# A change to a kernel

A Trainium2 kernel in Tile. Each change is traced through the code before it is run; then its result is given, and at the end why.

## The inputs

From the reference program:

~~~python
D_MODEL = 1024
BATCH = 1
SEQ = 1024
DEPTH = 1
MLA_HEADS = 8
QK_NOPE = 64
QK_ROPE = 32
V_HEAD = 64
Q_LORA = 256
KV_LORA = 128
ROPE_THETA = 10000.0
Q_BLOCK = 128
MLA_WIDTH = MLA_HEADS * V_HEAD
RWKV_HEADS = 8
RWKV_HEAD = 64
RWKV_WIDTH = RWKV_HEADS * RWKV_HEAD
DECAY_LORA = 64
A_LORA = 64
GATE_LORA = 128
GN_EPS = 64e-5
N_BRANCHES = 2
MIX_WIDTH = MLA_WIDTH + RWKV_WIDTH
FFN_HIDDEN = 2816
CONV_WIDTH = 3
NORM_EPS = 1e-6
MLA_COLS = Q_LORA + KV_LORA + QK_ROPE
RWKV_COLS = 3 * RWKV_WIDTH + A_LORA + 2 * DECAY_LORA + 2 * GATE_LORA
GATE_COLS = N_BRANCHES * D_MODEL
IN_COLS = MLA_COLS + RWKV_COLS + GATE_COLS
N_MIXERS = 4
D_FF = 4 * D_MODEL
RMS_EPS = 1e-6
CONV_KERNEL = 31
SHORT_CONV = 3
FOX_HEADS = 16
FOX_HEAD_DIM = D_MODEL // FOX_HEADS
GLA_HEADS = 4
GLA_DK = D_MODEL // 2
GLA_DV = D_MODEL
GLA_DK_HEAD = GLA_DK // GLA_HEADS
GLA_DV_HEAD = GLA_DV // GLA_HEADS
GLA_GATE_RANK = 16
GLA_TAU = 16.0
GLA_CHUNK = 64
_drawn_inputs = setup_inputs
def setup_inputs(seed=0):
    out = dict(first_inputs(seed))
    for name, value in second_inputs(seed + 1).items():
        if name != "x":
            out[name + "_2"] = value
    return out
def setup_inputs(seed=0):
    import zlib
    import numpy as np
    out = dict(_drawn_inputs(seed))
    spreads = {}
    factors = {'b_gate': 3.178,
     'q_a_norm_g': 8.0,
     'kv_a_norm_g': 8.0,
     'qn_norm_g': 8.0,
     'qr_norm_g': 8.0,
     'kn_norm_g': 8.0,
     'kr_norm_g': 8.0,
     'w2': 64.0,
     'a0': 14.144,
     'ln_x_b': 30.069,
     'ffn_conv_b': 19.98,
     'a_b_in_2': 67.212,
     'a_conv_b_2': 59.531,
     'a_ln_b_2': 86.914,
     'a_b_out_2': 60.801,
     'a2': 3.703,
     'k_k': 24.317,
     'k_a': 8.0,
     'r_k': 4.833,
     'ln_x_g': 8.0,
     'norm_ffn_g': 5.502,
     'mix_norm_2': 26.4,
     'mlp_norm_2': 3.738,
     'a_ln_g_2': 32.294}
    for name, (base, spread) in spreads.items():
        noise = np.random.default_rng([zlib.crc32(name.encode()), seed]).standard_normal(out[name].shape)
        drawn = base * np.exp(spread * noise) if base else spread * noise
        out[name] = __import__('jax').numpy.asarray(drawn.astype(out[name].dtype))
    for name, factor in factors.items():
        out[name] = (out[name] * factor).astype(out[name].dtype)
    return out
~~~

## The kernel

This version passes the check below. Parts that the changes do not touch are left out, as marked.

~~~python
import math
from contextlib import contextmanager
from itertools import zip_longest
import numpy as np
import concourse.bass as bass
import concourse.tile as tile
from concourse import mybir
F32 = mybir.dt.float32
F32R = mybir.dt.float32r
BF16 = mybir.dt.bfloat16
I32 = mybir.dt.int32
AF = mybir.ActivationFunctionType
# ... lines 13 to 17 left out
D = 1024
NF = 22
NM = 32
# ... lines 21 to 28 left out
PAR = {}
_n = 0
for _name, _w in [
    ("g_mix", 8), ("g_ffn", 8), ("g_mix2", 8), ("g_mlp", 8), ("b_gate", 16), ("q_a", 2), ("kv_a", 1),
    ("qn", 1), ("kn", 1), ("mup", 16), ("mun", 16), ("a0", 4), ("k_k", 4), ("k_a", 4), ("r_k", 4),
    ("fw", 66), ("fb", 22), ("ab_in", 16), ("cw", 248), ("cb", 8), ("al_g", 8), ("al_b", 8),
# ... lines 35 to 38 left out
CON = {"ident": 0, "trif": 128, "trib": 256, "maskf": 384, "maskb": 512, "bones": 640, "invf": 768, "rev": 784}
NCON = 912
BRO = {"qr": (0, 32), "kr": (32, 32), "lng": (64, 512), "lnb": (576, 512)}
# ... lines 42 to 44 left out
class Builder:
# ... lines 46 to 49 left out
    def pool(self, name, bufs=1, space=None):
        kw = {"name": name, "bufs": bufs, "reuse_waits": "tile"}
        if space is not None:
# ... lines 53 to 56 left out
    def par(self, name, i=0, p0=0, p1=128):
        o, _ = PAR[name]
        return self.par_t[p0:p1, o + i:o + i + 1]
    def con(self, name, w=128):
        o = CON[name]
        return self.con_t[:, o:o + w]
    def act(self, out, in_, func=AF.Copy, scale=1.0, bias=None, accum=None):
        kw = {}
        if bias is not None:
            kw["bias"] = bias
        if accum is not None:
            kw["accum_out"] = accum
        self.nc.scalar.activation(out=out, in_=in_, func=func, scale=scale, **kw)
    def consts(self):
        nc, d = self.nc, self.d
        cp = self.cp
        self.con_t = cp.tile([128, NCON], F32, name="con_t")
        nc.sync.dma_start(out=self.con_t, in_=d["con"])
        self.par_t = cp.tile([128, NPAR], F32, name="par_t")
        nc.sync.dma_start(out=self.par_t, in_=d["par"])
        self.eps = cp.tile([128, 2], F32, name="eps")
        nc.vector.memset(self.eps[:, 0:1], 1e-6)
        nc.vector.memset(self.eps[:, 1:2], 64e-5)
        self.ident = self.con("ident")
        self.ones = cp.tile([128, 128], F32, name="ones")
        nc.vector.memset(self.ones, 1.0 / D)
    def low(self, out, src, hi, pool=False):
        nc = self.nc
        eng = nc.gpsimd if pool else nc.vector
        eng.tensor_tensor(out=out, in0=src, in1=hi.bitcast(F32), op=ALU.subtract)
    def weight(self, src, w=1024, pool=False):
        nc = self.nc
        raw = self.wraw.tile([128, 1024], F32, name="raw", tag="raw")
        nc.sync.dma_start(out=raw[:, :w], in_=src)
# ... lines 91 to 94 left out
    def mm3(self, ps, lh, ll, rh, rl, first, last):
        mm = self.nc.tensor.matmul
        mm(ps, lh, rh, start=first, stop=False)
        mm(ps, lh, rl, start=False, stop=False)
        mm(ps, ll, rh, start=False, stop=last)
    def lin_cm(self, ps, hl, acts, half, k0=0, w0=0):
# ... lines 101 to 105 left out
    def lin_tm(self, ps, hls, acts, i, c0, w):
        n = len(acts)
        half, j = divmod(i, 4)
# ... lines 109 to 114 left out
    def split(self, src, act, g=None, pool=False):
        nc = self.nc
        if g is None:
            self.act(act[:, 0, :], src)
            self.low(act[:, 1, :], src, act[:, 0, :], pool)
        else:
            self.act(act[:, 0, :], src, scale=g)
            nc.vector.scalar_tensor_tensor(out=act[:, 1, :], in0=src, scalar=g, in1=act[:, 0, :].bitcast(F32),
                                           op0=ALU.mult, op1=ALU.subtract)
    def rsqrt(self, tp, v, scale, eps, shape, tag, eng=None, op=ALU.add):
        eng = eng or self.nc.vector
        a, b, r = [tp.tile(shape, F32, name=tag + n, tag=tag + n, bufs=2) for n in "abr"]
        eng.tensor_scalar(out=a, in0=v, scalar1=scale, scalar2=eps, op0=ALU.mult, op1=op)
        i = lambda t: t.bitcast(I32)
        eng.tensor_scalar(out=i(r), in0=i(a), scalar1=-0.5, scalar2=float(0x5F375A86), op0=ALU.mult, op1=ALU.add)
        for _ in range(3):
            eng.tensor_tensor(out=b, in0=r, in1=r, op=ALU.mult)
            eng.tensor_tensor(out=b, in0=b, in1=a, op=ALU.mult)
            eng.tensor_scalar(out=b, in0=b, scalar1=-0.5, scalar2=1.5, op0=ALU.mult, op1=ALU.add)
            eng.tensor_tensor(out=r, in0=r, in1=b, op=ALU.mult)
        return r
    def norm(self, xs, gname, actp, tmp, tag="act", bufs=4):
        nc = self.nc
        acts = [[None, None] for _ in range(8)]
        for half in range(2):
            xn = []
            for j in range(4):
                x = xs(4 * half + j) if callable(xs) else xs[4 * half + j]
                junk = tmp.tile([128, 1024], BF16, name="junk", tag="junk", bufs=1)
                ss = tmp.tile([128, 1], F32, name="ss", tag="ss", bufs=4)
                self.act(junk, x, AF.Square, accum=ss)
                r = self.rsqrt(tmp, ss, 1.0 / D, 1e-6, [128, 1], "nr")
                t = tmp.tile([128, 1056], F32, name="t4", tag="t4", bufs=bufs)[:, :1024]
                nc.vector.tensor_scalar(out=t, in0=x, scalar1=r, scalar2=None, op0=ALU.mult)
                xn.append(t)
            for k in range(8):
                ps = self.ps.tile([128, 512], F32, name="ps", tag="ps")
                for j in range(4):
                    nc.tensor.transpose(ps[:, j * 128:(j + 1) * 128], xn[j][:, k * 128:(k + 1) * 128], self.ident)
                a = actp.tile([128, 2, 512], F32R, name="act", tag=tag)
                self.split(ps, a, self.par(gname, k))
                acts[k][half] = a
        return acts
    def phase_in(self):
        nc, d = self.nc, self.d
        with self.pool("inact", 16) as actp, self.pool("intmp") as tmp, \
# ... lines 161 to 163 left out
            o, _ = PAR["mup"]
            nc.vector.tensor_tensor(out=al, in0=self.par_t[:, o:o + 16], in1=self.par_t[:, o + 16:o + 32], op=ALU.add)
            nc.vector.tensor_scalar(out=al, in0=al, scalar1=-1.0, scalar2=1.0, op0=ALU.mult, op1=ALU.add)
            self.alo = tmp.tile([128, 1024], F32, name="alo")
            with self.pool("whl", 4) as self.whl, self.pool("prep") as tp:
                self.t4 = lambda: tp.tile([128, 1056], F32, name="t4", tag="t4", bufs=6)
                big = []
                def xs(i):
                    if i % 3 == 0:
                        big.append(tp.tile([128, 3072], F32, name="xl", tag="qk", bufs=2))
# ... lines 174 to 178 left out
                for _ in self.in_first(tp):
                    next(work, None)
                for _ in work:
                    pass
            with self.pool("whl", 3) as self.whl, self.pool("strm") as tp:
                self.t4 = lambda: tp.tile([128, 1056], F32, name="t4", tag="t4", bufs=9)
                self.in_streams(tp)
    def in_tile(self, m):
        nc = self.nc
        hl = self.weight(self.d["w_r"][m])
        cp = self.t4()
        nc.gpsimd.memset(cp[:, 0:1], 0.0)
        nc.gpsimd.memset(cp[:, 1025:1026], 0.0)
        for half in range(2):
            ps = self.ps.tile([128, 512], F32, name="ps", tag="ps")
            self.lin_cm(ps, hl, self.acts, half)
            self.act(cp[:, 1 + 512 * half:513 + 512 * half], ps)
        u = self.t4()[:, :1024]
        nc.vector.tensor_scalar(out=u, in0=cp[:, 1:1025], scalar1=self.al[:, m:m + 1], scalar2=None, op0=ALU.mult)
        nc.vector.scalar_tensor_tensor(out=u, in0=cp[:, 0:1024], scalar=self.par("mup", m), in1=u,
                                       op0=ALU.mult, op1=ALU.add)
        nc.vector.scalar_tensor_tensor(out=u, in0=cp[:, 2:1026], scalar=self.par("mun", m), in1=u,
                                       op0=ALU.mult, op1=ALU.add)
# ... lines 202 to 204 left out
    def in_first(self, tp):
        nc, d = self.nc, self.d
        bank = self.bank
        for dr in range(2):
# ... lines 209 to 216 left out
            tri = self.con("trib" if dr else "trif")
            for i in range(8):
# ... lines 219 to 222 left out
                self.act(sg, ps, AF.Sigmoid)
# ... lines 224 to 230 left out
        for dr in range(2):
            u = self.in_tile(14 + dr)
            self.act(u, u, AF.Sigmoid)
# ... lines 234 to 238 left out
    def in_gate(self, m):
        hl = self.weight(self.d["w_g"][m])
        g = self.t4()[:, :1024]
        for half in range(2):
            ps = self.ps.tile([128, 512], F32, name="ps", tag="ps")
            self.lin_cm(ps, hl, self.acts, half)
            self.act(g[:, half * 512:half * 512 + 512], ps, AF.Sigmoid, bias=self.par("b_gate", m))
        self.nc.sync.dma_start(out=self.gates[m], in_=g)
    def in_streams(self, tp):
        rk = self.in_rk(0)
        m = 8
        for p in range(4):
# ... lines 251 to 258 left out
            for _ in range((1, 1, 2, 4)[p]):
# ... lines 260 to 264 left out
    def in_keys(self, tp, p, r, k):
# ... lines 266 to 268 left out
        sel = self.con("bones")[:, 0:128:64]
        hs = lambda t, j: t[:, j * 512:j * 512 + 512]
        t4 = lambda: self.t4()[:, :1024]
        a2 = tp.tile([128, 128], F32, name="a2", tag="a2", bufs=1)
        nc.sync.dma_start(out=a2[64:128], in_=d["a2"][:, p * 128:p * 128 + 128])
        A = t4()
        for j in range(2):
            ps = bank()
            nc.tensor.matmul(ps, a2[64:128], hs(self.alo, j)[64:128], start=True, stop=True)
            self.act(hs(A, j), ps, AF.Sigmoid, bias=self.par("a0", p))
        kk = t4()
        self.act(kk, k, AF.Square, scale=self.par("k_k", p))
        ps = bank()
        for i in range(8):
            nc.tensor.matmul(ps[:, 2 * i:2 * i + 2], kk[:, i * 128:(i + 1) * 128], sel, start=True, stop=True)
        rs = self.rsqrt(tp, ps[:, 0:16], 1.0, 1e-24, [128, 16], "kr", op=ALU.max)
        for j in range(2):
            ps = bank(4, 128)
            for i in range(4):
                for h in range(2):
                    c = 8 * j + 2 * i + h
                    nc.tensor.matmul(ps[h * 64:h * 64 + 64, i], bc(rs[:, c:c + 1], [128, 64]), self.ident, start=True, stop=True)
            stt(out=hs(kk, j), in0=hs(k, j), scalar=self.par("k_k", p), in1=ps.rearrange("p i t -> p (i t)"),
                op0=ALU.mult, op1=ALU.mult)
        km = t4()
        ts(out=km, in0=A, scalar1=1.0, scalar2=self.par("k_a", p), op0=ALU.subtract, op1=ALU.mult)
        stt(out=km, in0=km, scalar=1.0, in1=k, op0=ALU.add, op1=ALU.mult)
        tt(out=A, in0=kk, in1=A, op=ALU.mult)
        rk = k
        stt(out=rk, in0=r, scalar=self.par("r_k", p), in1=km, op0=ALU.mult, op1=ALU.mult)
        ps = bank()
# ... lines 300 to 303 left out
    def in_pair(self, tp, p, r, kk, bv, km):
# ... lines 305 to 308 left out
        for dr in range(2):
            step = -1 if dr else 1
            aa = tp.tile([128, 16, 64], F32, name="aa", tag="aa", bufs=2)
            for c0 in (0, 8):
                ch = lambda t: t[:, c0 * 64:c0 * 64 + 512].rearrange("p (c t) -> p c t", t=64)
                rows = slice(15 - c0, None if c0 else 7, -1) if dr else slice(c0, c0 + 8)
# ... lines 315 to 391 left out
    def in_merge(self, tp, p):
        nc = self.nc
        dx, dxt = self.dinv[p % 2, 0], self.dinv[p % 2, 1]
        for dr in range(2):
# ... lines 396 to 398 left out
            w1 = tp.tile([128, 16, 32], F32, name="w1", tag="w1")
# ... lines 400 to 424 left out
        for half in range(2):
# ... lines 426 to 478 left out
    def mla_prep(self, tp, cm, half):
# ... lines 480 to 486 left out
        for j, (a, n) in enumerate(parts):
            ss = tp.tile([128, 4], F32, name="ss3", tag="ss3", bufs=2)
# ... lines 489 to 492 left out
            rs = self.rsqrt(tp, ss, 1.0 / n, 1e-6, [128, 4], "cr")
            tt(out=cm[:, :, a:a + n], in0=cm[:, :, a:a + n], in1=bc(rs[:, :, None], [128, 4, n]), op=ALU.mult)
        kr = cm[:, :, 384:416]
        o, _ = BRO["kr"]
# ... lines 497 to 499 left out
        acts = []
# ... lines 501 to 532 left out
        rs = self.rsqrt(tp, qss, 1.0, 1e-6, [128, 4, 8, 3], "qr")
        o, _ = BRO["qr"]
# ... lines 535 to 545 left out
        for h in range(8):
            for j, (t, g) in enumerate(((q, gq), (k, self.par("kn")))):
                ps = pp.tile([128, 512], F32, name="ms", tag="ms")
                for i in range(4):
                    nc.tensor.transpose(ps[0:96, i * 128:(i + 1) * 128], t[:, i, h, :], self.ident)
# ... lines 551 to 555 left out
    def attn_setup(self, ap, heads):
        nc = self.nc
        self.qk = []
        for j in range(min(heads, 2)):
# ... lines 560 to 563 left out
            self.qk.append((qT, kT))
    def attn_load(self, h, ap):
        nc = self.nc
        raw = lambda: ap.tile([128, 512], F32, name="lq", tag="lq", bufs=2)
        for j, t in enumerate(self.qk[h % 2]):
# ... lines 569 to 580 left out
    def attn_sums(self, h, ap, pp):
# ... lines 582 to 586 left out
        for i in range(8):
            qq = slice(i * 128, i * 128 + 128)
            for c in range(2):
# ... lines 590 to 593 left out
                self.act(ps, ps, AF.Exp, bias=nm[:, i, c:c + 1], accum=es[:, i, c:c + 1])
# ... lines 595 to 602 left out
        tt(out=sm, in0=w[:, :, 0], in1=w[:, :, 1], op=ALU.add)
        self.act(sm, sm, AF.Ln)
        tt(out=sm, in0=mn, in1=sm, op=ALU.subtract)
        ps = pp.tile([128, 512], F32, name="as", tag="as", bufs=NAS)
        nc.tensor.transpose(ps[0:8, 0:128], sm, self.ident)
# ... lines 608 to 612 left out
    def attn_out(self, h, v, ap, pp):
# ... lines 614 to 616 left out
        for half in range(2):
# ... lines 618 to 634 left out
            tt(out=ob, in0=acc[0:64, :], in1=ob, op=ALU.add)
            nc.sync.dma_start(out=self.oab[h * 64:h * 64 + 64, c], in_=ob)
    def phase_rwkv(self, units=8, heads=8):
        nc = self.nc
        with self.pool("rw") as rp, self.pool("rt") as tp, self.pool("rps", 1, PSUM) as self.rpp, \
# ... lines 640 to 648 left out
            for g in range(9):
# ... lines 650 to 654 left out
                if g < heads:
                    v[g] = self.attn_load(g, ap)
                    both.append(self.attn_sums(g, ap, pp))
                if 0 < g <= heads:
                    both.append(self.attn_out(g - 1, v[g - 1], ap, pp))
                for _ in zip_longest(*both):
                    pass
    def rw_prep(self, g, rp, tp):
# ... lines 663 to 667 left out
        def load(t, src, q=slice(None)):
            nc.sync.dma_start(out=t[q].rearrange("k d q s t -> k (d q) (s t)"),
                              in_=src[:, :, q, 2 * g:2 * g + 2].rearrange("d q k s t -> k (d q) (s t)"))
# ... lines 671 to 673 left out
        load(bk, self.bkd)
        for h in range(2):
            load(lh[h], self.lhd, hb(h))
# ... lines 677 to 679 left out
        load(tb, self.tbd)
        for i in range(2):
            for dr in range(2):
                mask = self.con("maskb" if dr else "maskf")
# ... lines 684 to 690 left out
            for h in range(2):
                ps = bank(2, 4, 64)
                q = hb(h)
                for dr in range(2):
                    for p in range(4):
                        nc.tensor.transpose(ps[:, dr, p], bk[q, dr, p, i, :], self.ident[q, q])
                self.act(bkt[h][:, i], ps)
        return Z, lh, ab, bkt, tb
    def rw_scan(self, g, tp, Z, lh, ab, bkt, tb):
# ... lines 700 to 711 left out
        for i in range(2):
# ... lines 713 to 727 left out
            if g < 7 or i == 0:
# ... lines 729 to 731 left out
                tt(out=zt, in0=px, in1=zs, op=ALU.add)
# ... lines 733 to 743 left out
    def rw_out(self, od, tiles, g, tp, bank):
# ... lines 745 to 747 left out
        sm = tp.tile([128, 2, 8], F32, name="gs", tag="gs", bufs=2)
        va = tp.tile([128, 2, 8], F32, name="va", tag="va", bufs=2)
        for dr in range(2):
            nc.vector.tensor_reduce(out=sm[:, dr], in_=od[dr], axis=AX.X, op=ALU.add)
# ... lines 752 to 754 left out
            self.act(s2, od[dr], AF.Square)
            nc.vector.tensor_reduce(out=va[:, dr], in_=s2, axis=AX.X, op=ALU.add)
        rs = self.rsqrt(tp, va, 1.0 / 64, 64e-5, [128, 2, 8], "gr", pool)
        for dr in range(2):
            rows = slice(tiles[dr] * 128, tiles[dr] * 128 + 128)
            tt(out=od[dr], in0=od[dr], in1=bc(rs[:, dr, :, None], [128, 8, 64]), op=ALU.mult)
            y = od[dr].rearrange("p h e -> p (h e)")
            o, _ = BRO["lng"]
            tt(out=y, in0=y, in1=self.bro[:, o:o + 512], op=ALU.mult)
            vn = tp.tile([128, 8, 64], F32, name="vn", tag="vn")
            nc.sync.dma_start(out=vn.rearrange("p h e -> p (h e)"), in_=self.vt[rows, :])
            pool.tensor_tensor(out=vn, in0=vn, in1=bc(self.bon[:, tiles[dr], :, None], [128, 8, 64]), op=ALU.mult)
            o, _ = BRO["lnb"]
            tt(out=y, in0=y, in1=self.bro[:, o:o + 512], op=ALU.add)
            tt(out=od[dr], in0=od[dr], in1=vn, op=ALU.add)
            gl = tp.tile([128, 128], F32, name="gl", tag="gl")
            nc.sync.dma_start(out=gl, in_=self.dglo[dr][:, rows])
# ... lines 772 to 774 left out
            if g < 4:
                nc.sync.dma_start(out=self.obt[rows, :], in_=y)
                continue
            ot = tp.tile([128, 512], F32, name="ot", tag="vn")
            nc.sync.dma_start(out=ot, in_=self.obt[rows, :])
            pool.tensor_tensor(out=y, in0=y, in1=ot, op=ALU.add)
            po = bank(4, 128)
            for p in range(4):
                nc.tensor.transpose(po[:, p], y[:, p * 128:p * 128 + 128], self.ident)
            ob = tp.tile([128, 4, 128], F32, name="obs", tag="s2")
# ... lines 785 to 790 stand in the diff
    def wide_tile(self):
        return self.keep.tile([128, 1056], F32, name="t4", tag="t4", bufs=4)
    def half_tile(self):
        return self.ph.tile([128, 512], F32, name="sg", tag="sg", bufs=self.nsg)
    def bank2(self):
        return self.banks.tile([128, 512], F32, name="ps", tag="ps", bufs=8)
# ... lines 797 to 802 stand in the diff
        out = []
        for o in (0, 512):
            hl = self.pair(own)
            self.act(hl[:, 0, :], raw[:, o:o + 512])
            self.low(hl[:, 1, :], raw[:, o:o + 512], hl[:, 0, :], pool)
            out.append(hl)
        return out
    def cols(self, ps, w, acts, k0=0):
        n = len(acts)
        for k in range(n):
            q, o = divmod(k0 + k, 4)
            h, a, c = w[q], acts[k], slice(o * 128, o * 128 + 128)
            self.mm3(ps, h[:, 0, c], h[:, 1, c], a[:, 0, :], a[:, 1, :], k == 0, k == n - 1)
    def rows(self, ps, ws, acts, j, n):
        t = slice(j * 128, j * 128 + 128)
        for k, (a, w) in enumerate(zip(acts, ws)):
# ... lines 819 to 832 stand in the diff
            for j in range(4):
                nc.tensor.transpose(ps[:, j * 128:(j + 1) * 128], xn[j][:, k * 128:(k + 1) * 128], self.ident)
            a = self.pair()
            self.split(ps, a, self.par(gname, k))
            acts.append(a)
        return acts
    def add_rows(self, i, n, ps):
        r = self.R[i][:, n * 512:n * 512 + 512]
        self.nc.vector.tensor_tensor(out=r, in0=ps, in1=r, op=ALU.add)
    def mix(self, half):
        nc, d = self.nc, self.d
        tt = nc.vector.tensor_tensor
        hc = slice(half * 512, half * 512 + 512)
        for i in range(4 * half, 4 * half + 4):
            nc.sync.dma_start(out=self.R[i], in_=d["x"][i * 128:(i + 1) * 128, :])
        oa = []
        for k in range(8):
            src = self.oab if k < 4 else self.obb
            t = self.half_tile()
            nc.sync.dma_start(out=t, in_=src[(k % 4) * 128:(k % 4) * 128 + 128, hc])
            a = self.pair(True)
            self.split(t, a)
            oa.append(a)
        gm = []
        for m in range(8):
            w = self.weight1(d["w_o"][m])
            y = []
            for b in range(2):
                g = self.half_tile()
                nc.sync.dma_start(out=g, in_=self.gates[b * 8 + m][:, hc])
                ps = self.bank2()
                self.cols(ps, w, oa[4 * b:4 * b + 4], 4 * b)
                tt(out=g, in0=ps, in1=g, op=ALU.mult)
                y.append(g)
            nc.gpsimd.tensor_tensor(out=y[0], in0=y[0], in1=y[1], op=ALU.add)
            a = self.pair()
            self.split(y[0], a)
            gm.append(a)
        ps = [[self.bank2() for _ in range(2)] for _ in range(4)]
        for k in range(8):
            w, a = self.weight1(d["w_merge"][k]), gm[k]
            for i in range(4):
                t = slice(i * 128, i * 128 + 128)
                for n in range(2):
                    self.mm3(ps[i][n], a[:, 0, t], a[:, 1, t], w[n][:, 0, :], w[n][:, 1, :], k == 0, k == 7)
# ... lines 878 to 893 stand in the diff
        for j in js:
            wg = self.weight1(d["w_gate"][j])
# ... lines 896 to 959 stand in the diff
        dg = []
        for k in range(n):
            if k % 4 == 0:
                dg.append(self.pair(True))
            for b in range(2):
                i = (k0 + k) * 8 + j
                self.act(dg[-1][:, b, k % 4 * 128:k % 4 * 128 + 128], self.ident, scale=self.cw[:, b, i:i + 1].bitcast(F32))
        for h in range(2):
            hs = self.keep.tile([128, 2, 528], F32R, name="t4", tag="t4", bufs=4)
            o = h * 512 + k0
            self.split(hp[:, o:o + 511 + n], hs[:, :, :511 + n])
            for k in range(n):
                g, w = dg[k // 4], slice(k % 4 * 128, k % 4 * 128 + 128)
                self.mm3(acc[h], g[:, 0, w], g[:, 1, w], hs[:, 0, k:k + 512], hs[:, 1, k:k + 512], k == 0, k == n - 1)
    def conf_conv(self, j, hp, acc, halves):
        nc = self.nc
        np, ne = CONV[j]
        w = lambda k: self.par("cw", k * 8 + j)
        o, n = halves[0] * 512, len(halves) * 512
        t = self.cv[j][:, o:o + n]
        for k in range(np):
            x = hp[:, o + k:o + k + n]
            if k == 0:
                self.act(t, x, AF.Identity, scale=w(0), bias=self.par("cb", j))
            else:
                p = self.ph.tile([128, 1024], F32, name="tap", tag="tap", bufs=2)[:, :n]
                self.act(p, x, scale=w(k))
                nc.gpsimd.tensor_tensor(out=t, in0=p, in1=t, op=ALU.add)
        for h in halves:
            a, c = acc[h], slice(h * 512, h * 512 + 512)
            for k in range(np + ne, TAPS):
                x = hp[:, h * 512 + k:h * 512 + k + 512]
                if k == np:
                    nc.vector.tensor_scalar(out=a, in0=x, scalar1=w(k), scalar2=None, op0=ALU.mult)
                else:
                    nc.vector.scalar_tensor_tensor(out=a, in0=x, scalar=w(k), in1=a, op0=ALU.mult, op1=ALU.add)
            t = self.cv[j][:, c]
            nc.vector.tensor_tensor(out=t, in0=a, in1=t, op=ALU.add)
    def conf_mean(self, j, halves):
        for h in halves:
            self.nc.tensor.matmul(self.mean[h], self.ones, self.cv[j][:, h * 512:h * 512 + 512], start=j == 0, stop=j == 7)
    def conf_normed(self, half):
# ... lines 1002 to 1004 left out
        z, zr = self.bank2(), self.bank2()
        for j in range(8):
            t = self.cv[j][:, c]
            tt(out=t, in0=t, in1=self.mean[half], op=ALU.subtract)
            q = self.half_tile()
            self.act(q, t, AF.Square)
            nc.tensor.matmul(z, self.ones, q, start=j == 0, stop=j == 7)
        v = self.half_tile()
        self.act(v, z)
        pv = self.bank2()
        for i in range(4):
            nc.tensor.matmul(pv[:, i:i + 1], v[:, i * 128:(i + 1) * 128], self.ident[:, 0:1], start=True, stop=True)
        rs = self.rsqrt(self.keep, pv[:, 0:4], 1.0, 1e-6, [128, 4], "lr")
        for i in range(4):
            nc.tensor.transpose(zr[:, i * 128:(i + 1) * 128], bc(rs[:, i:i + 1], [128, 128]), self.ident)
        la = []
        for j in range(8):
            t = self.cv[j][:, c]
            tt(out=t, in0=t, in1=zr, op=ALU.mult)
            self.act(t, t, AF.Silu, scale=self.par("al_g", j), bias=self.par("al_b", j))
            a = self.pair(True)
# ... lines 1026 to 1040 stand in the diff
        self.split(self.par_t[:, o:o + n], self.cw)
        bo = self.pair(True).bitcast(F32)
        nc.sync.dma_start(out=bo, in_=d["a_bo"].to_broadcast([128, 1024]).rearrange("p (a e) -> p a e", a=2))
        for i in range(8):
            r = self.R[i].rearrange("p (a e) -> p a e", a=2)
# ... lines 1046 to 1057 stand in the diff
            if j < 6:
                self.conf_conv(j, hp, acc, (0, 1))
            else:
                self.conf_conv(j, hp, acc, (0,))
                if j == 7:
                    self.conf_mean(7, (0,))
                    ws = [self.weight2(d["a_out"][k], False, k % 2) for k in range(8)]
                    la = self.conf_normed(0)
# ... lines 1066 to 1072 stand in the diff
    def phase(self, name, raw, whl, nsg, npair):
        self.nsg, self.npair = nsg, npair
        with self.pool(name, 1) as self.ph, self.pool("raw", raw) as self.wraw:
            if whl:
                with self.pool("whl", whl) as self.whl:
                    yield
# ... lines 1079 to 1117 stand in the diff
    b = Builder(tc, d)
    with b.pool("cp") as b.cp, b.pool("dr", 1, DRAM) as dp:
        b.consts()
        b.dec = [dp.tile([4, 128, 1024], F32, name=f"dec{i}") for i in range(2)]
        b.vt = dp.tile([1024, 512], F32, name="vt")
        b.vz = dp.tile([16, 2, 64, 2, 4, 64], F32, name="vz")
        b.lhd = dp.tile([2, 4, 128, 16, 128], F32, name="lhd")
        b.bkd = dp.tile([2, 4, 128, 16, 128], F32, name="bkd")
        b.tbd = dp.tile([2, 4, 128, 16, 64], F32, name="tbd")
        b.gates = [dp.tile([128, 1024], F32, name=f"gates{i}") for i in range(16)]
        b.dglo = [dp.tile([128, 1024], F32, name=f"dglo{i}") for i in range(2)]
        b.oab = dp.tile([512, 1024], F32, name="oab")
        b.obb = dp.tile([512, 1024], F32, name="obb")
        b.obt = dp.tile([1024, 512], F32, name="obt")
        b.dmat = dp.tile([2, 128, 32, 32], F32, name="dmat")
        b.doff = dp.tile([2, 2, 2, 32, 16, 32], F32, name="doff")
        b.dinv = dp.tile([2, 2, 128, 32, 32], F32, name="dinv")
        b.qkd = dp.tile([2, 8, 96, 1024], F32, name="qkd")
        b.vd = dp.tile([1024, 512], F32, name="vd")
        with b.pool("early") as ep:
            b.bro = ep.tile([128, NBRO], F32, name="bro")
            tc.nc.sync.dma_start(out=b.bro, in_=d["bro"].to_broadcast([128, NBRO]))
            b.bon = ep.tile([128, 8, 8], F32, name="bon")
            b.pe = ep.tile([128, 2, 16, 4], F32, name="pe")
            b.phase_in()
            b.phase_rwkv()
        with b.pool("res") as res:
            b.R = [res.tile([128, 1024], F32, name=f"R{i}") for i in range(8)]
            b.tail()
def layout(inp):
# ... lines 1148 to 1152 left out
    def rows(w):
        return np.ascontiguousarray(w.reshape(w.shape[0] // 128, 128, w.shape[1]))
    def cols(v):
        return np.ascontiguousarray(v.reshape(-1, 128).T)
# ... lines 1157 to 1163 left out
    par = {n: None for n in PAR}
    for n, src in (("g_mix", "norm_mix_g"), ("g_ffn", "norm_ffn_g"), ("g_mix2", "mix_norm_2"), ("g_mlp", "mlp_norm_2"),
                   ("b_gate", "b_gate"), ("q_a", "q_a_norm_g"), ("kv_a", "kv_a_norm_g"), ("a0", "a0"), ("k_k", "k_k"),
                   ("k_a", "k_a"), ("r_k", "r_k"), ("fb", "ffn_conv_b"), ("ab_in", "a_b_in_2"), ("cb", "a_conv_b_2"),
                   ("al_g", "a_ln_g_2"), ("al_b", "a_ln_b_2")):
        par[n] = cols(L(src))
    one = np.ones(64, np.float32)
    for n, src in (("qn", "qn_norm_g"), ("kn", "kn_norm_g")):
        par[n] = np.concatenate([L(src), one])[:, None]
    mu = rw_order(L("shift_mu"))
    par["mup"], par["mun"] = cols(mu[0]), cols(mu[1])
    par["fw"] = np.concatenate([cols(t) for t in L("ffn_conv_w")], axis=1)
    par["cw"] = np.concatenate([cols(t) for t in L("a_conv_w_2")], axis=1)
    par_a = np.ascontiguousarray(np.concatenate([par[n] for n in PAR], axis=1))
# ... lines 1178 to 1182 left out
    con = np.zeros((128, NCON), np.float32)
    con[:, 0:128] = np.eye(128)
    con[:, 128:256] = np.where(c64 & (s <= t), -EM05, 0.0)
    con[:, 256:384] = np.where(c64 & (s >= t), -EM05, 0.0)
    con[:, 384:512] = np.where(a_cols, s < t, s <= t)
    con[:, 512:640] = np.where(a_cols, s < t, s <= 63 - t)
    con[:, 640:768] = c64
    con[:, 784:912] = c64 & (s + t == 63)
    con[:, 768:784] = (np.float32(10000.0) ** (-np.arange(0, 32, 2, dtype=np.float32) / np.float32(32))).astype(np.float32)
    return {
        "x": np.ascontiguousarray(f("x")[0]),
        "pos": np.ascontiguousarray(f("positions")[0].reshape(8, 128).T),
        "par": par_a,
        "onez": np.concatenate([np.ones((1, 1024), np.float32), np.zeros((63, 1024), np.float32)]),
        "bro": np.ascontiguousarray(bro),
        "con": con,
# ... lines 1199 to 1201 left out
        "w_uq": rows(L("w_uq")),
# ... lines 1203 to 1207 left out
        "w_merge": rows(L("w_merge")),
        "w_gate": cm(L("w_ffn_gate")),
        "w_up": cm(L("w_ffn_up")),
        "w_down": rows(L("w_ffn_down")),
        "a_in": cm(L("a_w_in_2")),
        "a_out": rows(L("a_w_out_2")),
        "a_bo": np.ascontiguousarray(f("a_b_out_2")),
        "w1": cm(L("mlp_w1_2")),
        "w2m": rows(L("mlp_w2_2")),
    }
def kernel(**inputs):
# ... lines 1219 to 1228 left out
    d["out"] = nc.dram_tensor("out_0", (S, D), F32, kind="ExternalOutput").ap()
# ... lines 1230 to 1232 left out
    return np.asarray(r.results[0]["out_0"]).reshape(1, S, D)
~~~

## The check

Each version is built for the chip and then run in the instruction-level simulator with its race detector on. The run must end, and the outputs must be finite and agree with the reference within bounds. A version can fail by a data race, a semaphore race, a deadlock, NaN or inf, wrong values, a read of memory that it has not written, or a refusal by the build. The simulator fills memory that was never written with NaN and refuses most reads of bytes that still belong to an earlier tile. Tile gives a tile its slot at its first write; tiles of one tag take their slots in the order in which the code first writes them, while other ready work may be reordered; a deadlock over slots is found when the kernel is built.

## Change 1, to the kernel above

~~~diff
--- before.py
+++ after.py
@@ -785,6 +785,8 @@
             self.act(ob, po)
             nc.sync.dma_start(out=self.obb[:, rows].rearrange("(q p) t -> p q t", p=128), in_=ob)
     def pair(self, own=False):
+        if own == "cv":
+            return self.ph.tile([128, 2, 512], F32R, name="cv", tag="cv", bufs=8)
         if own:
             return self.ph.tile([128, 2, 512], F32R, name="pair", tag="pair", bufs=self.npair)
         return self.keep.tile([128, 2, 512], F32R, name="act", tag="act", bufs=16)
@@ -797,6 +799,8 @@
     def weight1(self, src):
         hl = self.weight(src)
         return [hl[:, :, 0:512], hl[:, :, 512:1024]]
+    def weight_cv(self, src):
+        return self.weight2(src, "cv")
     def weight2(self, src, own=True, pool=False):
         raw = self.wraw.tile([128, 1024], F32, name="raw", tag="raw")
         self.nc.sync.dma_start(out=raw, in_=src)
@@ -819,14 +823,13 @@
             self.mm3(ps, a[:, 0, t], a[:, 1, t], w[n][:, 0, :], w[n][:, 1, :], k == 0, k == len(ws) - 1)
     def normed(self, half, gname):
         nc = self.nc
-        xn = []
-        for j in range(4):
-            x, t = self.R[4 * half + j], self.wide_tile()[:, :1024]
-            ss = self.keep.tile([128, 1], F32, name="ss", tag="ss", bufs=4)
-            self.act(t, x, AF.Square, accum=ss)
-            r = self.rsqrt(self.keep, ss, 1.0 / D, 1e-6, [128, 1], "nr")
-            nc.vector.tensor_scalar(out=t, in0=x, scalar1=r, scalar2=None, op0=ALU.mult)
-            xn.append(t)
+        xn = [self.wide_tile()[:, :1024] for _ in range(4)]
+        ss = self.keep.tile([128, 4], F32, name="ss", tag="ss", bufs=2)
+        for j, t in enumerate(xn):
+            self.act(t, self.R[4 * half + j], AF.Square, accum=ss[:, j:j + 1])
+        r = self.rsqrt(self.keep, ss, 1.0 / D, 1e-6, [128, 4], "nr")
+        for j, t in enumerate(xn):
+            nc.vector.tensor_scalar(out=t, in0=self.R[4 * half + j], scalar1=r[:, j:j + 1], scalar2=None, op0=ALU.mult)
         acts = []
         for k in range(8):
             ps = self.bank2()
@@ -878,16 +881,16 @@
         for i in range(4):
             for n in range(2):
                 self.add_rows(4 * half + i, n, ps[i][n])
-    def down(self, hid, ws, half, last=False):
-        for i in range(4):
+    def down(self, hid, ws, rows, last=False):
+        for r in rows:
+            half, i = divmod(r, 4)
             for n in range(2):
                 ps = self.bank2()
                 self.rows(ps, ws, [h[half] for h in hid], i, n)
-                self.add_rows(4 * half + i, n, ps)
+                self.add_rows(r, n, ps)
             if last:
-                r = 4 * half + i
                 self.nc.sync.dma_start(out=self.d["out"][r * 128:(r + 1) * 128, :], in_=self.R[r])
-    def ffn_block(self, acts, js):
+    def ffn_block(self, acts, js, mid=None):
         nc, d = self.nc, self.d
         tt, ts, stt = nc.vector.tensor_tensor, nc.vector.tensor_scalar, nc.vector.scalar_tensor_tensor
         hid = []
@@ -896,64 +899,83 @@
             cp = self.wide_tile()
             nc.gpsimd.memset(cp[:, 0:1], 0.0)
             nc.gpsimd.memset(cp[:, 1025:1026], 0.0)
+            up = [None, None]
             for half in range(2):
                 ps = self.bank2()
                 self.cols(ps, wg, acts[half])
                 self.act(cp[:, 1 + 512 * half:513 + 512 * half], ps)
+                if mid and not half:
+                    wu = self.weight1(d["w_up"][j])
+                    up[0] = self.bank2()
+                    self.cols(up[0], wu, acts[0])
+                    mid()
             t = self.wide_tile()[:, :1024]
             w = lambda i: self.par("fw", i * NF + j)
             ts(out=t, in0=cp[:, 1:1025], scalar1=w(1), scalar2=self.par("fb", j), op0=ALU.mult, op1=ALU.add)
             stt(out=t, in0=cp[:, 0:1024], scalar=w(0), in1=t, op0=ALU.mult, op1=ALU.add)
             stt(out=t, in0=cp[:, 2:1026], scalar=w(2), in1=t, op0=ALU.mult, op1=ALU.add)
             self.act(t, t, AF.Silu)
-            wu = self.weight1(d["w_up"][j])
+            if not mid:
+                wu = self.weight1(d["w_up"][j])
+            mid = None
             hh = []
             for half in range(2):
                 c = slice(half * 512, half * 512 + 512)
-                ps = self.bank2()
-                self.cols(ps, wu, acts[half])
+                ps = up[half]
+                if ps is None:
+                    ps = self.bank2()
+                    self.cols(ps, wu, acts[half])
                 tt(out=t[:, c], in0=ps, in1=t[:, c], op=ALU.mult)
                 a = self.pair(True)
                 self.split(t[:, c], a)
                 hh.append(a)
             hid.append(hh)
         return hid, [self.weight1(d["w_down"][j]) for j in js]
-    def mlp_block(self, acts, js):
+    def mlp_block(self, acts, js, load, mid=None):
         d = self.d
-        hid = []
-        for j in js:
-            w = self.weight1(d["w1"][j])
-            hh = []
-            for half in range(2):
-                ps = self.bank2()
-                self.cols(ps, w, acts[half])
-                t = self.half_tile()
-                self.act(t, ps, AF.Relu)
-                self.nc.vector.scalar_tensor_tensor(out=t, in0=ps, scalar=0.0, in1=t, op0=ALU.max, op1=ALU.mult)
-                a = self.pair(True)
-                self.split(t, a)
-                hh.append(a)
-            hid.append(hh)
-        return hid, [self.weight1(d["w2m"][j]) for j in js]
-    def conf_gated(self, acts, j, ww=None):
+        hid = [[None, None] for _ in js]
+        ws = {}
+        def up(i, half):
+            if i not in ws:
+                ws[i] = load(d["w1"][js[i]])
+            ps = self.bank2()
+            self.cols(ps, ws[i], acts[half])
+            t = self.half_tile()
+            self.act(t, ps, AF.Relu)
+            self.nc.vector.scalar_tensor_tensor(out=t, in0=ps, scalar=0.0, in1=t, op0=ALU.max, op1=ALU.mult)
+            a = hid[i][half] = self.pair(True)
+            self.split(t, a)
+        if mid:
+            for i in range(len(js)):
+                up(i, 0)
+            mid()
+            for i in range(len(js)):
+                up(i, 1)
+        else:
+            for i in range(len(js)):
+                for half in range(2):
+                    up(i, half)
+        return hid, [load(d["w2m"][j]) for j in js]
+    def conf_gated(self, acts, j, load, mid=None):
         nc, d = self.nc, self.d
         P = TAPS - 1
         hp = self.wide_tile()
         nc.gpsimd.memset(hp[:, 0:P], 0.0)
-        gs = []
-        for b in (1, 0):
-            w = ww[1 - b] if ww else self.weight2(d["a_in"][8 * b + j])
-            for half in range(2):
-                ps = self.bank2()
-                self.cols(ps, w, acts[half])
-                if b:
-                    g = self.half_tile()
-                    self.act(g, ps, AF.Sigmoid, bias=self.par("ab_in", 8 + j))
-                    gs.append(g)
-                else:
-                    o = P + half * 512
-                    nc.vector.scalar_tensor_tensor(out=hp[:, o:o + 512], in0=ps, scalar=self.par("ab_in", j),
-                                                   in1=gs[half], op0=ALU.add, op1=ALU.mult)
+        g, ws = [None, None], [None, None]
+        for b, half in ((1, 0), (0, 0), (1, 1), (0, 1)) if mid else ((1, 0), (1, 1), (0, 0), (0, 1)):
+            if not ws[b]:
+                ws[b] = load(d["a_in"][8 * b + j])
+            if mid and b and half:
+                mid()
+            ps = self.bank2()
+            self.cols(ps, ws[b], acts[half])
+            if b:
+                g[half] = self.half_tile()
+                self.act(g[half], ps, AF.Sigmoid, bias=self.par("ab_in", 8 + j))
+            else:
+                o = P + half * 512
+                nc.vector.scalar_tensor_tensor(out=hp[:, o:o + 512], in0=ps, scalar=self.par("ab_in", j),
+                                               in1=g[half], op0=ALU.add, op1=ALU.mult)
         return hp
     def conf_pe(self, j, hp, acc):
         k0, n = CONV[j]
@@ -1026,15 +1048,12 @@
             self.split(t, a, pool=j % 3 == 2)
             la.append(a)
         return la
-    def conf_out(self, la, ws, half, between=None):
-        for n in range(2):
-            for i in range(4):
-                ps = self.bank2()
-                self.rows(ps, ws, la, i, n)
-                self.add_rows(4 * half + i, n, ps)
-            if between and not n:
-                between()
-    def conf(self, acts, ww):
+    def conf_out(self, la, ws, half, n):
+        for i in range(4):
+            ps = self.bank2()
+            self.rows(ps, ws, la, i, n)
+            self.add_rows(4 * half + i, n, ps)
+    def conf(self, acts, hp):
         nc, d = self.nc, self.d
         o, n = PAR["cw"]
         self.cw = self.ph.tile([128, 2, n], F32R, name="cw")
@@ -1046,12 +1065,11 @@
             nc.gpsimd.tensor_tensor(out=r, in0=r, in1=bo, op=ALU.add)
         self.mean = [self.bank2() for _ in range(2)]
         self.cv = []
-        hp = self.conf_gated(acts, 0, ww)
         for j in range(8):
-            nxt = self.conf_gated(acts, j + 1) if j < 7 else None
+            nxt = self.conf_gated(acts, j + 1, self.weight2) if j < 7 else None
             if j:
                 self.conf_mean(j - 1, (0, 1))
-            self.cv.append(self.ph.tile([128, 1024], F32, name=f"cv{j}"))
+            self.cv.append(self.ph.tile([128, 1024], F32, name="cv", tag="cv", bufs=8))
             acc = [self.bank2() for _ in range(2)]
             if CONV[j][1]:
                 self.conf_pe(j, hp, acc)
@@ -1066,7 +1084,8 @@
                 self.conf_conv(j, hp, acc, (1,))
             hp = nxt
         self.conf_mean(7, (1,))
-        self.conf_out(la, ws, 0)
+        for n in range(2):
+            self.conf_out(la, ws, 0, n)
         la = self.conf_normed(1)
         return la, ws
     @contextmanager
@@ -1079,39 +1098,49 @@
             else:
                 yield
     def tail(self, phases=("mix", "ffn", "conf", "mlp")):
-        d = self.d
         BL = 3
-        acts = None
-        two = lambda g, f=lambda h: None: [(f(h), self.normed(h, g))[1] for h in range(2)]
+        acts = [None, None]
+        def second(gname):
+            def f():
+                acts[1] = self.normed(1, gname)
+            return f
         with self.pool("keep") as self.keep, self.pool("banks", 1, PSUM) as self.banks:
-            if "mix" in phases:
-                with self.phase("mix", 3, 4, 5, 8):
-                    acts = two("g_ffn", self.mix)
-            if "ffn" in phases:
-                acts = acts or two("g_ffn")
-                with self.phase("ffn", 3, 5, 1, 6):
-                    for j0 in range(0, NF, BL):
-                        hid, ws = self.ffn_block(acts, range(j0, min(NF, j0 + BL)))
-                        if j0 + BL < NF:
-                            for h in range(2):
-                                self.down(hid, ws, h)
-                        else:
-                            acts = two("g_mix2", lambda h: self.down(hid, ws, h))
-            if "conf" in phases:
-                if "ffn" not in phases:
-                    acts = two("g_mix2")
-                with self.phase("conf", 2, 0, 3, 8):
-                    la, ws = self.conf(acts, None)
-                    self.conf_out(la, ws, 1, lambda: acts.__setitem__(0, self.normed(0, "g_mlp")))
-                acts[1] = self.normed(1, "g_mlp")
-            if "mlp" in phases:
-                if "conf" not in phases:
-                    acts = two("g_mlp")
-                with self.phase("mlp", 3, 5, 3, 6):
-                    for j0 in range(0, NM, BL):
-                        hid, ws = self.mlp_block(acts, range(j0, min(NM, j0 + BL)))
-                        for h in range(2):
-                            self.down(hid, ws, h, j0 + BL >= NM)
+            with self.phase("mix", 3, 4, 5, 8):
+                if "mix" in phases:
+                    self.mix(0)
+                    acts[0] = self.normed(0, "g_ffn")
+                    self.mix(1)
+                elif "ffn" in phases:
+                    acts[0] = self.normed(0, "g_ffn")
+                if "ffn" in phases:
+                    self.down(*self.ffn_block(acts, range(NF % BL), second("g_ffn")), range(8))
+            with self.phase("ffn", 3, 5, 2, 6):
+                if "ffn" in phases:
+                    for j in range(NF % BL, NF, BL):
+                        hid, ws = self.ffn_block(acts, range(j, j + BL))
+                        if j + BL < NF:
+                            self.down(hid, ws, range(8))
+                    self.down(hid, ws, range(6))
+                if "conf" in phases:
+                    acts[0] = self.normed(0, "g_mix2")
+                if "ffn" in phases:
+                    self.down(hid, ws, range(6, 8))
+                if "conf" in phases:
+                    hp = self.conf_gated(acts, 0, self.weight1, second("g_mix2"))
+            with self.phase("conf", 2, 0, 3, 8):
+                if "conf" in phases:
+                    la, ws = self.conf(acts, hp)
+                    self.conf_out(la, ws, 1, 0)
+                if "mlp" in phases:
+                    acts[0] = self.normed(0, "g_mlp")
+                if "conf" in phases:
+                    self.conf_out(la, ws, 1, 1)
+                if "mlp" in phases:
+                    self.down(*self.mlp_block(acts, range(NM % BL), self.weight_cv, second("g_mlp")), range(8))
+            with self.phase("mlp", 3, 5, 3, 6):
+                if "mlp" in phases:
+                    for j in range(NM % BL, NM, BL):
+                        self.down(*self.mlp_block(acts, range(j, j + BL), self.weight1), range(8), j + BL == NM)
 INS = ["x", "onez", "pos", "par", "bro", "con", "w_mla", "w_r", "w_g", "w_uq", "w_ukv", "w2", "a2", "g2", "w_o", "w_merge",
        "w_gate", "w_up", "w_down", "a_in", "a_out", "a_bo", "w1", "w2m"]
 def body(tc, d):
~~~

### Trace

**Step 1. The diff, hunk by hunk.**
- `pair`: new branch `own == "cv"`, tag `cv` in `self.ph`, bufs=8, [128, 2, 512] F32R.
- `weight_cv`: calls `weight2(src, "cv")`, two pairs per weight.
- `normed`: four `t4` tiles are requested up front, and one `ss` [128, 4] with bufs=2 feeds a single `rsqrt` on tag `nr`.
- `down`: takes a row range in place of a half.
- `ffn_block`: new `mid`, called between half 0 and half 1 of the gate projection; `up[0]` holds a bank across it.
- `mlp_block`: `load` and `mid` parameters, with half 0 of every j first when `mid` is set.
- `conf_gated`: `load` and `mid`, and a new order of (b, half).
- `conf_out`, `conf`: one n per call; `hp` comes from outside; the `cv{j}` names become tag `cv`, bufs=8.
- `tail`: blocks straddle the phases; nsg of `ffn` goes from 1 to 2.

**Step 2. The `cv` tag and `weight_cv`.** A `cv` conv tile is 1024 F32 = 4096 bytes per partition, and so is the pair. Eight slots replace eight named tiles, so the space is level. In the conf phase `mlp_block` runs `range(NM % BL)` = `range(2)`: two w1 weights take four `cv` pairs and two w2m weights take four more, eight in all. The conv tiles last serve as inputs in `conf_normed(1)`, whose split writes go to `pair(True)` tiles, so the eight slots come free without needing anything from the MLP. This closes.

**Step 3. `normed` alone.** `self.act(t, ..., accum=ss[:, j:j + 1])` for j = 0..3 writes all four columns of `ss` before `rsqrt` reads them. `r[:, j:j + 1]` is a [128, 1] scalar operand, legal on the Vector engine. Tile follows accesses to each tile, so these reads wait for their writers. The values match the per-row form. One fact matters later: each `nc.tensor.transpose(ps[:, j * 128:...], xn[j][...])` group runs over j = 0..3 inside every k, and all eight k read all four tiles. The four `t4` tiles are therefore live together until k = 7.

**Step 4. `down` and row order.** `divmod(r, 4)` gives half and i, and `add_rows(r, n, ps)` addresses the same R tile as before. `range(6)` finishes rows 0..5, then `normed(0, "g_mix2")` reads rows 0..3, which are complete. Rows 6 and 7 finish before `second("g_mix2")` reads rows 4..7. Values hold.

**Step 5. Banks across `mid` in `ffn_block`.** The tag `ps` has eight slots. `up[0]` holds one, and the gate bank of half 0 is drained by `self.act(cp[:, 1:513], ps)`. `normed` uses its banks one at a time, each drained by `split`. At least six others can rotate, so no PSUM slot cycle arises.

**Step 6. Does `t4` have enough slots across `mid`?** The only allocator is `wide_tile`: `self.keep.tile([128, 1056], F32, name="t4", tag="t4", bufs=4)`, which the diff leaves unchanged. The first trip in the mix phase is `ffn_block(acts, range(NF % BL), second("g_ffn"))`, with NF % BL = 22 % 3 = 1, so j = 0 and `mid` is set.

The four tiles of `normed(0, "g_ffn")` are released after their transposes. `mix(1)` makes no `t4` tile in its printed lines. So all four slots can be free when `cp` arrives.
- `nc.gpsimd.memset(cp[:, 0:1], 0.0)` is `cp`'s first write: slot 1 of 4.
- half 0: `self.act(cp[:, 1:513], ps)`.
- `mid()` → `normed(1, "g_ffn")`: xn[0], xn[1], xn[2] take slots 2, 3, 4 at their Square writes.
- xn[3]'s first write, the Square of `self.R[7]`, needs a fifth slot.

**Step 7. Can any of the four be released first?** xn[0..2] are read by the transposes, which also need xn[3] from j = 3 of k = 0 onward; the last reads of xn[0..2] belong to k = 7. A release of xn[0] would require transposes for k = 1..7. Could these run ahead of the j = 3 transpose of k = 0? Even with free reordering, they would have to fill the banks of all eight k with only the j = 0..2 quarters. Eight bank tiles would be needed with `up[0]` holding one, and bank k cannot be released without its j = 3 transpose. Seven banks cannot cover eight k. That leaves `cp`.

**Step 8. Can `cp` be released?** Its remaining accesses are `self.act(cp[:, 513:1025], ps)` for half 1 and the `ts`/`stt` reads of `cp[:, 1:1025]`, `cp[:, 0:1024]` and `cp[:, 2:1026]`. The half-1 bank comes from `self.cols(ps, wg, acts[1])`. `acts[1]` is set by `mid`, each of its pairs being a `split` of a bank holding all four transposes, xn[3]'s among them.

The chain is: xn[3] write → slot of `cp` → half-1 activation of `cp` → `cols` on `acts[1]` → split → transpose of xn[3] → xn[3] write. It is a cycle.

**Step 9. Could reordering avoid it by writing `cp` later?** Tiles of one tag are first written in code order, so `cp`'s memset precedes xn[0..3], and `cp` holds its slot before them. No other allocation of `t4` intervenes. The cycle does not depend on timing.

**Step 10. `conf_gated` with `mid`.** The same shape recurs: `hp = self.wide_tile()` is written by memset and by (0, 0), then `mid()` asks for four more `t4` tiles, while (0, 1) still writes `hp` from `acts[1]`. That is again five live tiles in four slots, met later. The two `sg` slots suffice, since g[0] is finished at (0, 0).

**Step 11. `mlp_block` with `mid`.** No `t4` tile is held across `mid`; half tiles are consumed into pairs, and `hid` holds four of eight `pair` slots at most once conf's `la` is done. This place is sound.

**Step 12. Space.** The one visible growth is two 2 KiB `sg` slots in `ffn`, where no `sg` tile was requested before; the total with the left-out lines is not formed. The mix phase's tags keep their sizes.

**Step 13. Weighing.** The arithmetic and row order hold. The fault met first is the `t4` cycle in the first gated block of the mix phase: `cp` plus four xn tiles against bufs=4, on every schedule. Slots are assigned when the kernel is built, so the forecast is that the build finds a deadlock over the tag `t4` before any value is computed.

Verdict before the run: it deadlocks (chance of passing: 3 in 100).

### Result

The version deadlocked.

~~~text
DeadlockException: Deadlock detected!
Tile t4_12733 (needed by I-12738, InstActivation from kernel.py::69) is waiting for a slot of tag 't4' (without tag= or offset=, a tile's tag is its name) of pool 'keep' (bufs=4); all of that tag's slots are held by t4_12671, t4_12730, t4_12731, t4_12732.
If the tiles on a line above must be live at the same time, raise bufs= for their tag or give some of them another tag.
  line 1259, in kernel: with tile.TileContext(nc, schedule_with_timeline_sim=True) as tc:
~~~

## Trying a fix

Steps 6 to 9 found this cycle: t4_12733 is xn[3] of the mid `normed`, t4_12730 to t4_12732 are xn[0..2], t4_12671 is `cp`, and I-12738 is the Square. Step 10 gives its repeat. A repair must allocate `cp` and `hp` after `mid`; finished products can wait in banks.

~~~diff
--- before.py
+++ after.py
@@ -897,12 +897,8 @@
         for j in js:
             wg = self.weight1(d["w_gate"][j])
-            cp = self.wide_tile()
-            nc.gpsimd.memset(cp[:, 0:1], 0.0)
-            nc.gpsimd.memset(cp[:, 1025:1026], 0.0)
             up = [None, None]
             for half in range(2):
                 ps = self.bank2()
                 self.cols(ps, wg, acts[half])
-                self.act(cp[:, 1 + 512 * half:513 + 512 * half], ps)
                 if mid and not half:
                     wu = self.weight1(d["w_up"][j])
@@ -910,4 +906,9 @@
                     self.cols(up[0], wu, acts[0])
                     mid()
+                if not half:
+                    cp = self.wide_tile()
+                    nc.gpsimd.memset(cp[:, 0:1], 0.0)
+                    nc.gpsimd.memset(cp[:, 1025:1026], 0.0)
+                self.act(cp[:, 1 + 512 * half:513 + 512 * half], ps)
             t = self.wide_tile()[:, :1024]
             w = lambda i: self.par("fw", i * NF + j)
@@ -960,12 +961,8 @@
         nc, d = self.nc, self.d
         P = TAPS - 1
-        hp = self.wide_tile()
-        nc.gpsimd.memset(hp[:, 0:P], 0.0)
         g, ws = [None, None], [None, None]
         for b, half in ((1, 0), (0, 0), (1, 1), (0, 1)) if mid else ((1, 0), (1, 1), (0, 0), (0, 1)):
             if not ws[b]:
                 ws[b] = load(d["a_in"][8 * b + j])
-            if mid and b and half:
-                mid()
             ps = self.bank2()
             self.cols(ps, ws[b], acts[half])
@@ -974,4 +971,9 @@
                 self.act(g[half], ps, AF.Sigmoid, bias=self.par("ab_in", 8 + j))
             else:
+                if not half:
+                    if mid:
+                        mid()
+                    hp = self.wide_tile()
+                    nc.gpsimd.memset(hp[:, 0:P], 0.0)
                 o = P + half * 512
                 nc.vector.scalar_tensor_tensor(out=hp[:, o:o + 512], in0=ps, scalar=self.par("ab_in", j),
~~~

Each mid `normed` now finds four `t4` slots that no tile waiting on `acts[1]` holds, and `cp` or `hp` follows once the transposes end. Two of eight banks are held across `mid` in `ffn_block`, one in `conf_gated`, whose g[0] keeps one of two `sg` slots. No tile grows, so space is unchanged by the patch. The remaining risk is a second fault in the straddled phases, such as the shared `cv` tag or left-out lines; passing is likely. Chance of passing: 83 in 100.

The patched version passed the check.

The run confirms that the patched version builds and passes in the simulator; it was not run on a chip. The patch cures the fault and keeps `mid`. Its price is that half 0's write to `cp` or `hp` waits for a `t4` slot that `mid` gives up. The `conf_gated` hunk was not tested alone. "A repair must allocate `cp` and `hp` after `mid`" is too strong: the message also offers a larger `bufs=` or another tag.

## Why change 1 failed

The rule comes from the message: a tile of tag `t4` waits until one of the four slots of pool `keep` is free, so the build deadlocks when the release of every tile that holds a slot depends on the tile that waits. In the kernel before the change, `normed` was never called while a `cp` or `hp` had writes left, so no `t4` tile that held a slot waited on the result of `normed`, and its four tiles could get theirs.

On a chip. The build stops while the instructions are being ordered, so no program exists and nothing reaches a chip.

The trace in hindsight. The forecast before the first run was right and rests on the right cause. Steps 6 to 8 decided it. Step 7 properly ruled out early release of the first three `xn` tiles: seven banks cannot hold eight partly transposed groups. One sentence of step 6 is false: `wide_tile` is not the only allocator of `t4`, since `conf_pe` requests `hs` from `self.keep` under the same tag. The forecast does not depend on it, because `ffn_block` makes no call to `conf_pe`. The second place named, `hp` in `conf_gated` (step 10), was likely not reached in the failing build; the patched version changes it too, so no run shows that place failing. Step 9 rests on the rule that tiles of one tag are first written in code order. Step 12 formed no space total because of left-out lines; the patched version adds no slot, and its pass shows that the change's own tiles fit.

To carry over. When a change moves a call that allocates from a shared tag into the middle of a block, count every tile of that tag that already holds a slot and whose remaining uses depend on the call's result or on a tile of that tag first written after the call's, add the call's own tiles live at once, and compare the sum with `bufs`. A tile whose remaining uses depend neither on the call nor on a tile of that tag first written after the call's can still give up its slot.
